# A change to a kernel

A Trainium2 kernel in raw Bass. Each change is traced through the code before it is run; then its result is given, and at the end why.

## The inputs

From the reference program:

~~~python
D_MODEL = 1024
BATCH = 1
SEQ = 512
DEPTH = 1
CHUNK = 64
Q_BLOCK = 128
FOX_HEADS = 8
FOX_HEAD_DIM = 64
FOX_WIDTH = FOX_HEADS * FOX_HEAD_DIM
GLA_HEADS = 4
GLA_KEY_DIM = 128
GLA_VAL_DIM = 256
GLA_QK_WIDTH = GLA_HEADS * GLA_KEY_DIM
GLA_V_WIDTH = GLA_HEADS * GLA_VAL_DIM
GLA_GATE_RANK = 16
GLA_GATE_TEMP = 16.0
GLA_NORM_EPS = 1e-5
PEER_HEADS = 8
PEER_N_KEYS = 128
PEER_N_EXPERTS = PEER_N_KEYS * PEER_N_KEYS
PEER_QUERY_DIM = 256
PEER_HALF = PEER_QUERY_DIM // 2
PEER_TOPK = 16
PEER_TOKEN_BLOCK = 128
ALPHA = (2.0 * DEPTH) ** 0.25
BETA = (8.0 * DEPTH) ** -0.25
LN_EPS = 1e-5
IN_SPLIT_SIZES = (FOX_WIDTH, FOX_WIDTH, FOX_WIDTH, FOX_HEADS,
                  GLA_QK_WIDTH, GLA_QK_WIDTH, GLA_V_WIDTH, GLA_V_WIDTH, GLA_GATE_RANK,
                  D_MODEL, D_MODEL)
IN_WIDTH = sum(IN_SPLIT_SIZES)
IN_SPLIT_POINTS = tuple(int(v) for v in np.cumsum(IN_SPLIT_SIZES)[:-1])
kernel_name = "hybrid_fox_gla_peer_block"
_drawn_inputs = setup_inputs
def setup_inputs(seed: int = 0) -> dict:
    key = jax.random.key(seed)
    ks = jax.random.split(key, 17)
    f32 = jnp.float32
    nrm = lambda k, shape: jax.random.normal(k, shape, f32)
    L = DEPTH
    return {
        "x": nrm(ks[0], (BATCH, SEQ, D_MODEL)),
        "w_in": nrm(ks[1], (L, D_MODEL, IN_WIDTH)) * D_MODEL ** -0.5,
        "fox_f_bias": 3.0 + 0.5 * nrm(ks[2], (L, FOX_HEADS)),
        "gla_gate_up": nrm(ks[3], (L, GLA_GATE_RANK, GLA_QK_WIDTH)) * GLA_GATE_RANK ** -0.5,
        "gla_gate_bias": 0.1 * nrm(ks[4], (L, GLA_QK_WIDTH)),
        "gla_norm_gain": 1.0 + 0.02 * nrm(ks[5], (L, GLA_HEADS, GLA_VAL_DIM)),
        "w_out_fox": nrm(ks[6], (L, FOX_WIDTH, D_MODEL)) * FOX_WIDTH ** -0.5,
        "w_out_gla": nrm(ks[7], (L, GLA_V_WIDTH, D_MODEL)) * GLA_V_WIDTH ** -0.5,
        "w_out": nrm(ks[8], (L, D_MODEL, D_MODEL)) * (D_MODEL ** -0.5 * BETA),
        "ln1_gain": 1.0 + 0.02 * nrm(ks[9], (L, D_MODEL)),
        "ln1_bias": 0.02 * nrm(ks[10], (L, D_MODEL)),
        "peer_w_query": nrm(ks[11], (L, D_MODEL, PEER_HEADS, PEER_QUERY_DIM)) * D_MODEL ** -0.5,
        "peer_sub_keys": nrm(ks[12], (L, PEER_HEADS, 2, PEER_N_KEYS, PEER_HALF)) * PEER_HALF ** -0.5,
        "peer_expert_u": nrm(ks[13], (L, PEER_N_EXPERTS, D_MODEL)) * D_MODEL ** -0.5,
        "peer_expert_v": nrm(ks[14], (L, PEER_N_EXPERTS, D_MODEL)) * BETA,
        "ln2_gain": 1.0 + 0.02 * nrm(ks[15], (L, D_MODEL)),
        "ln2_bias": 0.02 * nrm(ks[16], (L, D_MODEL)),
    }
def setup_inputs(seed=0):
    import zlib
    import numpy as np
    out = dict(_drawn_inputs(seed))
    spreads = {}
    factors = {'gla_norm_gain': 3.729, 'ln2_gain': 2.862, 'ln2_bias': 2.858}
    for name, (base, spread) in spreads.items():
        noise = np.random.default_rng([zlib.crc32(name.encode()), seed]).standard_normal(out[name].shape)
        drawn = base * np.exp(spread * noise) if base else spread * noise
        out[name] = __import__('jax').numpy.asarray(drawn.astype(out[name].dtype))
    for name, factor in factors.items():
        out[name] = (out[name] * factor).astype(out[name].dtype)
    return out
~~~

## The kernel

This version passes the check below. Parts that the changes do not touch are left out, as marked.

~~~python
from contextlib import ExitStack
import concourse.bass as bass
from concourse import mybir
ALU = mybir.AluOpType
ACT = mybir.ActivationFunctionType
AX = mybir.AxisListType
F32 = mybir.dt.float32
F32R = mybir.dt.float32r
BF16 = mybir.dt.bfloat16
U32 = mybir.dt.uint32
P = 128
D = 1024
S = 512
KC = D // P
# ... lines 15 to 23 left out
NKEY = 128
TOPK = 16
HP = 2 * PH
# ... lines 27 to 30 left out
QW = 1024
RING = 8
STAGE = 4
# ... lines 34 to 38 left out
DENSE = TB - 1
# ... lines 40 to 54 left out
CHUNK_PICKS = 8
FIRST_PICK = 6
LAST_PICK = 122
LN_FIRST = 123
TAIL_TILES = 5
# ... lines 60 to 69 stand in the diff
          ln1_gain, ln1_bias, ln2_gain, ln2_bias, keysT, expert_uT, expert_v, out):
    gate_dram = nc.dram_tensor("gate_scratch", [NKEY, P, ND], F32, kind="Internal").ap()
    act_dram = nc.dram_tensor("activation_scratch", [NKEY, P, S], F32, kind="Internal").ap()
    with ExitStack() as ctx:
        origin = (nc.sbuf_base + 127) // 128 * 128
        ctx.enter_context(nc.sbuf_tensor("arena", [P, (411 * KIB // 2 + 128) // 4], F32))
        def at(name, shape, dt, kib):
            return nc.alloc_sbuf_tensor_at(name, shape, dt, offset=origin + int(kib * KIB))
        stage = at("stage", [P, STAGE, QW], F32, 0)
        w_hi = at("w_hi", [P, RING, QW], F32R, 16)
        w_lo = at("w_lo", [P, RING, QW], F32R, 48)
        x_hi = at("x_hi", [P, KC, S], F32R, 80)
        x_lo = at("x_lo", [P, KC, S], F32R, 96)
        Q = 112
# ... lines 84 to 120 left out
        top_i = at("top_i", [P, TB, HP, TOPK], U32, Q + 40)
        keys = at("keys", [P, HP, NKEY], F32, Q + 52)
        score = at("score", [P, SC_SLOTS, TB, NKEY], F32, Q + 60)
        pairs = at("pairs", [P, PH, NCAND], F32, Q + 68)
        cand = at("cand", [P, PH, TOPK * TOPK], F32, Q + 68)
# ... lines 126 to 131 stand in the diff
        wt_lo = at("wt_lo", [P, WT, ND], F32R, Q + 69)
        ln_g2 = at("ln_g2", [P, D], F32, 80)
        ln_b2 = at("ln_b2", [P, D], F32, 84)
        E = Q + 80
        ident = at("ident", [P, P], F32, E)
# ... lines 137 to 139 left out
        iota_n = at("iota_n", [P, NKEY], F32, E + 1.5)
# ... lines 141 to 162 left out
        act_out = [at("act_out_a", [P, S], F32, Q + 56), at("act_out_b", [P, S], F32, Q + 58)]
# ... lines 164 to 179 left out
        bank = [ctx.enter_context(nc.psum_tensor(f"bank{i}", [P, 512], F32)) for i in range(8)]
# ... lines 181 to 183 left out
        def sem(name):
            return ctx.enter_context(nc.semaphore(name))
        landed = [sem(f"landed{i}") for i in range(STAGE)]
        hi_done, split_done, quarter_used = sem("hi_done"), sem("split_done"), sem("quarter_used")
        const_made, pool_step = sem("const_made"), sem("pool_step")
        xt_in = [sem(f"xt_in{i}") for i in range(5)]
        small_in, gate_up_in, bias_in, gla_gain_in, gain_in = sem("small_in"), sem("gate_up_in"), sem("bias_in"), sem("gla_gain_in"), sem("gain_in")
        xt_hi, xt_split = sem("xt_hi"), sem("xt_split")
        sel_made, sel_ready = sem("sel_made"), sem("sel_ready")
        small_done, glr_ready, ff_ready, cum_ready = sem("small_done"), sem("glr_ready"), sem("ff_ready"), sem("cum_ready")
        aux_done, proj_evac = sem("aux_done"), sem("proj_evac")
        la_ready, kdec_ready = sem("la_ready"), sem("kdec_ready")
        warm_made = sem("warm_made")
        ind_made, tot_turned, etot_ready = sem("ind_made"), sem("tot_turned"), sem("etot_ready")
        z_parts, later_ready, la_hi_done, la_split = sem("z_parts"), sem("later_ready"), sem("la_hi_done"), sem("la_split")
        fill_done, fill_evac = sem("fill_done"), sem("fill_evac")
        fox_logits, fox_max, fox_exp, fox_norm = sem("fox_logits"), sem("fox_max"), sem("fox_exp"), sem("fox_norm")
        fox_turned, fox_pT, fox_pv, fox_hi, fox_split = sem("fox_turned"), sem("fox_pT"), sem("fox_pv"), sem("fox_hi"), sem("fox_split")
        kv_done, state_done, o_read, o_evac = sem("kv_done"), sem("state_done"), sem("o_read"), sem("o_evac")
        rms_sqrt, silu_ready, o_gated = sem("rms_sqrt"), sem("silu_ready"), sem("o_gated")
        wout_done = sem("wout_done")
        oT_done, oT_hi, oT_split = sem("oT_done"), sem("oT_hi"), sem("oT_split")
        sig_ready, merged, m_hi_done, m_split = sem("sig_ready"), sem("merged"), sem("m_hi_done"), sem("m_split")
        x_in, ln_var, ln_sqrt, x1_ready, acc_ready = sem("x_in"), sem("ln_var"), sem("ln_sqrt"), sem("x1_ready"), sem("acc_ready")
        x1T_done, x1T_hi, x1T_split = sem("x1T_done"), sem("x1T_hi"), sem("x1T_split")
        q_evac, keys_in = sem("q_evac"), sem("keys_in")
        q_part, q_tokens, q_turned = sem("q_part"), sem("q_tokens"), sem("q_turned")
        sc_done, sc_evac, first_done = sem("sc_done"), sem("sc_evac"), sem("first_done")
        best_ready, gate_exp, eidx_ready = sem("best_ready"), sem("gate_exp"), sem("eidx_ready")
        zeros_made, zero_filled, scat_ready = sem("zeros_made"), sem("zero_filled"), sem("scat_ready")
        scattered = [sem(f"scattered{b}") for b in range(DENSE)]
        gathered = [sem(f"gathered{i}") for i in range(GATHER)]
        act_got = [sem(f"act_got{i}") for i in range(NPICK // CHUNK_PICKS)]
        picked, value_split = sem("picked"), sem("value_split")
        act_written = [sem("act_written_a"), sem("act_written_b")]
        gates_in = [sem(f"gates_in{i}") for i in range(UNITS_HELD)]
        act_in = [sem(f"act_in{i}") for i in range(UNITS_HELD)]
        gelu_done, wt_mul, wt_hi_done, wt_done = sem("gelu_done"), sem("wt_mul"), sem("wt_hi_done"), sem("wt_done")
# ... lines 222 to 227 stand in the diff
        first_query = first_wout + 8
        first_expert = first_query + HP
        first_value = first_expert + NKEY
        X_PIECES = [0, 1, 2, 4, 6, 8]
        PT_UNITS = ["fq", "fk", "z", "fv", "sfx", "tot"]
# ... lines 233 to 237 left out
        first_fill = 4 * STREAMED.index("gk")
        def fill_quarters_used(halves):
            used = 0
            for h in range(halves):
# ... lines 242 to 244 left out
                elif r == TB - 1:
                    used += 2
            return used
        def wait_fill(eng, p):
            name, r = FILL[p]
            if name == "gq":
                eng.wait_ge(quarter_used, first_fill + 4 + r + 1)
            elif r == TB - 1:
                eng.wait_ge(quarter_used, 4 * STREAMED.index(name) + 4)
            else:
                eng.wait_ge(fill_done, sum(q != "gq" and rr < TB - 1 for q, rr in FILL[:p + 1]))
# ... lines 256 to 261 left out
            return c + 1 if c < Q_LATE else c + 2
        def wait_product(eng, name, r):
            if name in AUX:
                eng.wait_ge(aux_done, 4 * AUX.index(name) + r + 1)
            else:
                by_column = name in ("fq", "fk", "gq")
# ... lines 268 to 277 stand in the diff
            def load(n, src, width=QW):
                if n >= STAGE:
                    wait_split(sp, n - STAGE)
                sp.dma_start(stage[:, n % STAGE, 0:width], src).then_inc(landed[n % STAGE], 16)
            def load_x(j):
                k = slice(X_PIECES[j], X_PIECES[j + 1])
                sp.dma_start(xT_raw[:, k, :], xT[:, k, :]).then_inc(xt_in[j], 16)
            def zero_fill(f):
                if f == 0:
                    sp.wait_ge(zeros_made, 1)
                u = NKEY * ND // P // FILLS
# ... lines 289 to 294 left out
            for n in range(first_expert):
# ... lines 296 to 319 left out
        def _(pool):
            steps = [0]
            def step(ins):
                steps[0] += 1
                ins.then_inc(pool_step, 1)
                pool.wait_ge(pool_step, steps[0])
# ... lines 326 to 348 left out
            def split_low(n, slot, width):
                pool.wait_ge(hi_done, n + 1)
                nc.gpsimd.tensor_tensor(w_lo[:, slot, 0:width], stage[:, slot % STAGE, 0:width],
                                        w_hi[:, slot, 0:width], ALU.subtract).then_inc(split_done, 1)
# ... lines 353 to 360 left out
            for n in range(1, first_expert):
# ... lines 362 to 368 left out
                fox = first_merge <= n < first_wout and (n - first_merge) % 4 == 3
# ... lines 370 to 386 left out
            def scatter_head(b, h):
# ... lines 388 to 391 left out
                for k in range(h * HEAD_PICKS, (h + 1) * HEAD_PICKS):
                    due = tiles_due(cells_sent[0])
                    if cells_sent[0] == 0 or due > tiles_due(cells_sent[0] - 1):
                        pool.wait_ge(quarter_used, first_expert + due)
# ... lines 396 to 408 left out
            pool.wait_ge(quarter_used, first_value)
            for k in range(4):
                gather_row(k)
            for parity in range(2):
                pool.wait_ge(act_written[parity], 16 * NKEY // 2)
# ... lines 414 to 416 left out
            for k in range(4, NPICK):
                gather_row(k)
                while acts_due < min(NPICK, 2 * k, k + 2 * CHUNK_PICKS):
                    gather_act(acts_due)
                    acts_due += 1
# ... lines 422 to 429 stand in the diff
            def columns(dst, a_hi, a_lo, kc=KC):
                n = quarter[0]
                pe.wait_ge(split_done, n + 1)
                s = n % RING
                for k in range(kc):
                    c = slice(k * P, (k + 1) * P)
                    ins = mm3(dst, w_hi[:, s, c], w_lo[:, s, c], a_hi[:, k, :], a_lo[:, k, :], k == 0, k == kc - 1)
                quarter[0] += 1
                return ins.then_inc(quarter_used, 1)
            def rows(dsts, a_hi, a_lo):
                for q in range(4):
                    n = quarter[0]
                    pe.wait_ge(split_done, n + 1)
                    s = n % RING
                    for kk in range(2):
                        k = 2 * q + kk
                        c = slice(kk * 512, kk * 512 + 512)
                        for t in range(TB):
                            r = slice(t * P, (t + 1) * P)
                            ins = mm3(dsts[t][:], a_hi[:, k, r], a_lo[:, k, r], w_hi[:, s, c], w_lo[:, s, c],
                                      k == 0, k == KC - 1)
                    ins.then_inc(quarter_used, 1)
# ... lines 452 to 457 left out
            for k in range(3):
                pe.wait_ge(xt_in[X_PIECES.index(k)], 16)
# ... lines 460 to 465 left out
            ins.then_inc(quarter_used, 1)
            quarter[0] += 1
            for k in range(3, KC):
                if k in X_PIECES:
                    pe.wait_ge(xt_in[X_PIECES.index(k)], 16)
                ins = mm(bank[7][0:SMALL, :], small_sb[:, k, :], xT_raw[:, k, :], start=False, stop=(k == KC - 1))
            ins.then_inc(small_done, 1)
            for u, name in enumerate(PT_UNITS):
# ... lines 474 to 487 left out
                elif name == "sfx":
                    pe.wait_ge(later_ready, 1)
                    for t in range(TB):
                        pe.wait_ge(la_split, t + 1)
                        mm(b[t][:], later_r[:], la_lo[:, t, :], start=True, stop=False)
                        mm(b[t][:], later_r[:], la_hi[:, t, :], start=False, stop=True).then_inc(aux_done, 1)
# ... lines 494 to 503 left out
            pe.wait_ge(proj_evac, 4 * PT_UNITS.index("sfx") + 3)
            def fill(i, quarters=range(4)):
                p, half = divmod(i, 2)
                name, r = FILL[p]
                dst = fill_bank[p]
                opens = half == 0 and quarters[0] == 0
# ... lines 510 to 662 left out
            for t in range(1, TB):
                for half in range(2):
                    for k in range(KC):
# ... lines 666 to 668 left out
                        if t == TB - 1 and k % 2 == 1:
                            ins.then_inc(quarter_used, 1)
# ... lines 671 to 691 left out
            ins.then_inc(quarter_used, Q_LATE)
            quarter[0] += Q_LATE
            pe.wait_ge(keys_in, 16)
            def key_scores(c, blocks):
                ts = range(TB) if blocks is None else range(blocks)
# ... lines 697 to 700 left out
            for c in range(Q_LATE, HP):
# ... lines 702 to 712 left out
                else:
                    if c == Q_LATE + 1:
                        pe.wait_ge(q_evac, Q_LATE + 2)
                        for j in range(Q_LATE):
                            ins = mm(bank[7][:, j * P:(j + 1) * P], qT[:, j, DENSE * P:S], keys[:, j, :], start=True, stop=True)
# ... lines 718 to 724 left out
            def score_tile(tile):
                n = first_expert + tile
                s = n % RING
                wait_split(pe, n)
                if tile >= 2:
                    pe.wait_ge(gelu_done, tile - 1)
# ... lines 731 to 739 stand in the diff
                s, w = n % RING, v % WT
                r, c = slice((b - 1) * P, b * P), slice(half * 512, half * 512 + 512)
                return mm3(bank[2 * b + half][:], wt_hi[:, w, r], wt_lo[:, w, r], w_hi[:, s, c], w_lo[:, s, c],
                           v == 0, v == NKEY - 1)
            for v in range(NKEY - TAIL_TILES):
# ... lines 745 to 749 left out
                ins.then_inc(quarter_used, 1)
            for v in range(NKEY - TAIL_TILES, NKEY):
                wait_split(pe, first_value + v)
            pe.wait_ge(wt_done, NKEY)
            for b in range(1, TB):
                for half in range(2):
                    for v in range(NKEY - TAIL_TILES, NKEY):
# ... lines 757 to 759 left out
        def _(sc):
            act_f = nc.scalar.activation
            steps = [0]
            def step(ins):
                steps[0] += 1
                ins.then_inc(act_step, 1)
                sc.wait_ge(act_step, steps[0])
            next_hi = [0]
            def round_quarter(n, slot, width, land, free):
                sc.wait_ge(landed[slot % STAGE], land)
                if free is not None:
                    sc.wait_ge(quarter_used, free)
                act_f(w_hi[:, slot, 0:width], stage[:, slot % STAGE, 0:width], ACT.Copy).then_inc(hi_done, 1)
# ... lines 773 to 780 stand in the diff
            sc.dma_start(gate_up_sb[GRANK:GRANK + 1, :], gate_bias).then_inc(gate_up_in, 16)
            sc.dma_start(f_bias, fox_f_bias.rearrange("a h -> h a")).then_inc(bias_in, 16)
            for k in range(KC):
                if k == 2:
                    ahead(0)
                if k in X_PIECES:
                    sc.wait_ge(xt_in[X_PIECES.index(k)], 16)
                act_f(x_hi[:, k, :], xT_raw[:, k, :], ACT.Copy).then_inc(xt_hi, 1)
            ahead(3)
            sc.wait_ge(const_made, 1)
            act_f(later_r[:], later[:], ACT.Copy).then_inc(later_ready, 1)
            sc.wait_ge(small_done, 1)
            act_f(glrT[0:GRANK, :], bank[7][32:32 + GRANK, :], ACT.Copy).then_inc(glr_ready, 1)
# ... lines 794 to 798 left out
            for u, name in enumerate(PT_UNITS):
                if name == "z":
                    sc.wait_ge(sel_made, 1)
                    act_f(head_sel[:], head_sel_raw[:], ACT.Copy).then_inc(sel_ready, 1)
                if name == "fv":
                    act_f(tmp[:, 0, 0:1], eps_col, ACT.Exp)
                for r in range(4):
# ... lines 806 to 812 left out
                    if name == "fq":
                        if r == 0:
                            sc.wait_ge(xt_split, KC)
                        act_f(fqT[:, r, :], b[:], ACT.Copy, scale=FD ** -0.5).then_inc(proj_evac, 1)
                    elif name == "fk":
                        act_f(fkT[:, r, :], b[:], ACT.Copy).then_inc(proj_evac, 1)
                    elif name == "fv":
                        act_f(fv[:, r, :], b[:], ACT.Copy).then_inc(proj_evac, 1)
                    elif name == "z" and r % 2 == 1:
# ... lines 822 to 831 left out
                        if r == 3:
                            for t in range(TB):
                                sc.wait_ge(la_ready, t + 1)
                                act_f(la_hi[:, t, :], la[:, t, :], ACT.Copy).then_inc(la_hi_done, 1)
# ... lines 836 to 842 left out
            def evac_fill(p):
                name, r = FILL[p]
                wait_fill(sc, p)
                if name == "gq":
                    act_f(gqT[:, r, :], fill_bank[p][:], ACT.Copy, scale=GK ** -0.5).then_inc(fill_evac, 1)
                elif name == "gg0":
                    act_f(silu_a[:, r, :], fill_bank[p][:], ACT.Silu).then_inc(fill_evac, 1)
                else:
# ... lines 851 to 853 left out
                    act_f(gv[:, r, c:c + 512], fill_bank[p][:], ACT.Copy).then_inc(fill_evac, 1)
            for i in range(NS + 5):
# ... lines 856 to 865 left out
                if i == 3:
                    sc.wait_ge(tot_turned, 1)
                    act_f(tiny[:, 80:80 + GH * NCH], bank[6][:, 0:GH * NCH], ACT.Copy).then_inc(etot_ready, 1)
# ... lines 869 to 925 left out
            sc.wait_ge(quarter_used, first_wout)
# ... lines 927 to 932 left out
            def round_x1(t):
                for half in range(2):
                    sc.wait_ge(x1T_done, 2 * t + half + 1)
                    act_f(x_hi[:, 4 * half:4 * half + 4, t * P:(t + 1) * P],
                          bank[2 * t + half][:].rearrange("p (k t) -> p k t", k=4), ACT.Copy).then_inc(x1T_hi, 1)
# ... lines 938 to 946 left out
            def evac_scores(e):
                sc.wait_ge(sc_done, e)
                if e <= Q_LATE:
                    act_f(score[:, e - 1, 0:DENSE, :], score_bank[e - 1][:, 0:ND].rearrange("p (t n) -> p t n", t=DENSE),
                          ACT.Copy).then_inc(sc_evac, 1)
                elif e == Q_LATE + 1:
                    act_f(score[:, :, DENSE, :], bank[7][:].rearrange("p (c n) -> p c n", c=Q_LATE),
                          ACT.Copy).then_inc(sc_evac, 1)
                else:
                    c = e - 2
                    sc.wait_ge(first_done, max(score_event(c - SC_SLOTS), Q_LATE + 1))
                    act_f(score[:, c % SC_SLOTS, :, :], score_bank[c][:].rearrange("p (t n) -> p t n", t=TB),
                          ACT.Copy).then_inc(sc_evac, 1)
            for c in range(Q_LATE):
                sc.wait_ge(q_part, c + 1)
                act_f(qT[:, c, 0:ND], bank[c][:, 0:ND], ACT.Copy).then_inc(q_evac, 1)
# ... lines 963 to 965 left out
            sc.wait_ge(quarter_used, first_query + Q_LATE)
            act_f(tmp[:, 0, 0:Q_LATE * P], bank[7][:, 0:Q_LATE * P], ACT.Copy).then_inc(q_tokens, 1)
            for c in range(Q_LATE, HP):
                ahead(first_query + c + 5)
                if c == Q_LATE + 1:
                    sc.wait_ge(q_turned, 1)
                    act_f(qT[:, 0:Q_LATE, DENSE * P:S], bank[0][:, 0:Q_LATE * P].rearrange("p (c n) -> p c n", c=Q_LATE),
                          ACT.Copy).then_inc(q_evac, 1)
# ... lines 974 to 977 left out
                sc.wait_ge(quarter_used, first_query + c + 1)
                if c >= Q_SLOTS:
                    sc.wait_ge(sc_done, score_event(c - Q_SLOTS) if c >= Q_SLOTS + Q_LATE else Q_LATE + 1)
                act_f(qT[:, c % Q_SLOTS, :], q_bank[c][:], ACT.Copy).then_inc(q_evac, 1)
# ... lines 982 to 989 left out
            def gelu_tile(t):
                sc.wait_ge(quarter_used, first_expert + t + 1)
                if t >= 2:
                    sc.wait_ge(act_written[t % 2], 16 * (t // 2))
                act_f(act_out[t % 2][:], bank[t % 2][:], ACT.Gelu).then_inc(gelu_done, 1)
            def store_tile(t):
                sc.wait_ge(gelu_done, t + 1)
                sc.dma_start(act_dram[t], act_out[t % 2][:]).then_inc(act_written[t % 2], 16)
            def load_acts(u):
                for parity in range(2):
                    sc.wait_ge(act_written[parity], 16 * (2 * u + 2))
# ... lines 1001 to 1005 left out
                        sc.wait_ge(scattered[b], 16 * NPICK)
                sc.dma_start(gates[u % UNITS_HELD][:], gate_dram[UNIT * u:UNIT * u + UNIT].rearrange("c p t -> p c t")
                             ).then_inc(gates_in[u % UNITS_HELD], 16)
            def round_weight(v):
                sc.wait_ge(wt_mul, v + 1)
# ... lines 1011 to 1017 stand in the diff
                    round_weight(0)
# ... lines 1019 to 1025 stand in the diff
                    load_gates(0)
                    load_gates(1)
            load_acts(2)
            load_gates(2)
            for half in range(2):
                act_f(bank[half][:], x1[:, DENSE, half * 512:half * 512 + 512], ACT.Copy, scale=ALPHA).then_inc(acc_ready, 1)
# ... lines 1032 to 1034 left out
            for v in range(1, NKEY):
                round_weight(v)
                if v + 3 < NKEY:
                    ahead(first_value + v + 3)
# ... lines 1039 to 1051 left out
        def _(dve):
            v = nc.vector
            steps = [0]
            def step(ins):
                steps[0] += 1
                ins.then_inc(dve_step, 1)
                dve.wait_ge(dve_step, steps[0])
            v.memset(warm[:], 1.0).then_inc(warm_made, 1)
            for k in range(KC):
                dve.wait_ge(xt_hi, k + 1)
                v.tensor_tensor(x_lo[:, k, :], xT_raw[:, k, :], x_hi[:, k, :], ALU.subtract).then_inc(xt_split, 1)
                if k == 1:
                    dve.wait_ge(hi_done, 1)
                    v.tensor_tensor(w_lo[:, 0, :], stage[:, 0, :], w_hi[:, 0, :], ALU.subtract).then_inc(split_done, 1)
# ... lines 1066 to 1074 left out
            v.tensor_tensor(cum_parts[32:32 + FH, :], cum[:], cum_parts[0:FH, :], ALU.subtract).then_inc(cum_ready, 1)
# ... lines 1076 to 1083 left out
            for parts, raw, doubled in ((glr_parts, glrT, 64), (up_parts, gate_up_sb, 32)):
# ... lines 1085 to 1088 left out
                v.tensor_tensor(parts[rest:rest + GRANK + 1, :], raw[:], parts[0:GRANK + 1, :],
                                ALU.subtract).then_inc(z_parts, 1)
            for r in range(TB):
                dve.wait_ge(proj_evac, 8 + r + 1)
                v.scalar_tensor_tensor(out=la[:, r, :], in0=la[:, r, :], scalar=0.0, in1=tmp[:, r % 2, :],
                                       op0=ALU.min, op1=ALU.subtract).then_inc(la_ready, 1)
            for r in range(TB):
                dve.wait_ge(la_hi_done, r + 1)
                v.tensor_tensor(la_lo[:, r, :], la[:, r, :], la_hi[:, r, :], ALU.subtract).then_inc(la_split, 1)
            NS = FH * TB
            for i in range(NS + 5):
                r = (i - FILL_LAG) // 2
                if i % 2 == 0 and 0 <= r < TB:
                    dve.wait_ge(proj_evac, 4 * PT_UNITS.index("sfx") + r + 1)
# ... lines 1103 to 1130 left out
            for r in range(NCH // 2):
                for h in range(GH):
                    dve.wait_ge(kv_done, 4 * (2 * r + h // 2) + 4)
                    for a in range(2):
# ... lines 1135 to 1140 left out
                        else:
                            dve.wait_ge(state_done, n if a else n - 2 * GH + 2)
                            v.scalar_tensor_tensor(out=state[:, a, h, :], in0=state[:, 1 - a, h, :],
                                                   scalar=etot[:, h, 2 * r + a:2 * r + a + 1], in1=kv,
                                                   op0=ALU.mult, op1=ALU.add).then_inc(state_done, 1)
# ... lines 1146 to 1159 left out
            for k in range(KC):
                dve.wait_ge(oT_hi, k + 1)
                v.tensor_tensor(o_lo[:, k, :], bank[k][:], o_hi[:, k, :], ALU.subtract).then_inc(oT_split, 1)
            def split_merged(d):
                dve.wait_ge(m_hi_done, d + 1)
                v.tensor_tensor(m_lo_parts[d // 4][:, d % 4, :], sig_b[:, d % 2, :], m_hi[:, d, :],
                                ALU.subtract).then_inc(m_split, 1)
            for d in range(KC):
                b = bank[4 * (d % 2):4 * (d % 2) + 4]
                dve.wait_ge(sig_ready, 2 * d + 2)
                dve.wait_ge(quarter_used, first_merge + 4 * d + 4)
                v.tensor_tensor(sig_a[:, d % 2, :], sig_a[:, d % 2, :], b[3][:], ALU.mult)
                step(v.tensor_tensor(sig_b[:, d % 2, :], sig_b[:, d % 2, :], b[2][:], ALU.mult))
                v.tensor_tensor(sig_b[:, d % 2, :], sig_a[:, d % 2, :], sig_b[:, d % 2, :], ALU.add).then_inc(merged, 1)
# ... lines 1174 to 1181 left out
            def norm_apply(src, t, gain, bias, var, sqrt, done, parts=1):
# ... lines 1183 to 1187 left out
                for part in range(parts):
                    c = slice(part * D // parts, (part + 1) * D // parts)
                    v.scalar_tensor_tensor(out=src[:, c], in0=src[:, c], scalar=sd[:, t:t + 1], in1=bias[:, c],
                                           op0=ALU.mult, op1=ALU.add).then_inc(done, 1)
            def split_x1(t):
                for half in range(2):
                    dve.wait_ge(x1T_hi, 2 * t + half + 1)
                    k = slice(4 * half, 4 * half + 4)
                    v.tensor_tensor(x_lo[:, k, t * P:(t + 1) * P], bank[2 * t + half][:].rearrange("p (k t) -> p k t", k=4),
                                    x_hi[:, k, t * P:(t + 1) * P], ALU.subtract).then_inc(x1T_split, 1)
            dve.wait_ge(x_in, 16)
            dve.wait_ge(gain_in, 32)
            for t in range(TB):
                for half in range(2):
                    if t < TB - 1:
                        dve.wait_ge(wout_done, 2 * t + half + 1)
                    else:
                        dve.wait_ge(quarter_used, first_wout + 4 * half + 4)
# ... lines 1206 to 1216 left out
            def add_pick(k):
                dve.wait_ge(gathered[k % GATHER], 16 * (k // GATHER + 1))
                for half in range(2):
                    c = slice(half * 512, half * 512 + 512)
                    if k >= 1:
                        dve.wait_ge(picked, 2 * k - 1 + half)
                    v.scalar_tensor_tensor(out=acc0[:, c] if k == NPICK - 1 else bank[half][:], in0=gat[:, k % GATHER, c],
                                           scalar=weight[:, k:k + 1], in1=bank[half][:],
                                           op0=ALU.mult, op1=ALU.add).then_inc(picked, 1)
            def weigh_picks(c):
                r = slice(c * CHUNK_PICKS, (c + 1) * CHUNK_PICKS)
                dve.wait_ge(act_got[c], 16 * CHUNK_PICKS)
                step(v.tensor_tensor(weight[:, r], weight[:, r], g0[:, r], ALU.mult))
# ... lines 1230 to 1236 stand in the diff
                clock[0] += us
                while next_split[0] <= clock[0] / TILE_US + 3:
                    split_value(next_split[0])
                    next_split[0] += 1
                    clock[0] += 1.25
            def top16(vals, idx, src, rows_n):
                us = 0.2 * rows_n
                for a in range(rows_n):
                    ins = v.max(vals[:, a, 0:8], src[:, a, :])
                step(ins)
                passed(us)
                for a in range(rows_n):
                    ins = v.max_index(idx[:, a, 0:8], vals[:, a, 0:8], src[:, a, :])
                step(ins)
                passed(1.6 * us)
                for a in range(rows_n):
                    ins = v.match_replace(src[:, a, :], vals[:, a, 0:8], src[:, a, :], NEG_REPLACE)
                step(ins)
                passed(1.6 * us)
# ... lines 1256 to 1297 left out
            def second_level(t):
                top16(best, pos, pairs, PH)
                v.tensor_tensor(ijg[:, t % 2, 2, :].rearrange("p (h k) -> p h k", h=PH), best[:],
                                best[:, :, 0:1].broadcast_to(heads), ALU.subtract).then_inc(best_ready, 1)
# ... lines 1302 to 1326 left out
            def finish_gates(t):
# ... lines 1328 to 1332 left out
                dst = g0 if t == DENSE else scat_gate[:, t, :]
                step(v.tensor_tensor(dst.rearrange("p (h k) -> p h k", h=PH), gx, share, ALU.mult))
            def add_earlier_heads(t):
# ... lines 1336 to 1345 left out
                v.tensor_tensor(scat_gate[:, t, TOPK:NPICK], scat_gate[:, t, TOPK:NPICK], weight[:, TOPK:NPICK],
                                ALU.add).then_inc(scat_ready, 1)
            def cells(dst, t, width):
                step(v.tensor_scalar(spare[:], spare[:], float(width), float(t * P), ALU.mult, ALU.add))
                step(v.tensor_scalar(spare[:], spare[:], token[:], None, ALU.add))
                return v.tensor_copy(dst, spare[:])
            def expert_numbers(t):
                step(v.scalar_tensor_tensor(out=spare[:], in0=ijg[:, t % 2, 0, :], scalar=float(NKEY), in1=ijg[:, t % 2, 1, :],
                                            op0=ALU.mult, op1=ALU.add))
# ... lines 1355 to 1357 left out
            for t in range(TB):
# ... lines 1359 to 1362 left out
                finish_gates(t)
                if t < DENSE:
                    add_earlier_heads(t)
                    cells(scat_idx[:, t, :], t, ND).then_inc(scat_ready, 1)
                else:
# ... lines 1368 to 1374 stand in the diff
                if k == 0:
                    dve.wait_ge(gates_in[u % UNITS_HELD], 16 * (u // UNITS_HELD + 1))
                    dve.wait_ge(act_in[u % UNITS_HELD], 16 * (u // UNITS_HELD + 1))
                a = act[u % UNITS_HELD][:, k, :]
                v.tensor_tensor(a, a, gates[u % UNITS_HELD][:, k, :], ALU.mult).then_inc(wt_mul, 1)
            def weight_low(w):
                dve.wait_ge(wt_hi_done, w + 1)
                v.tensor_tensor(wt_lo[:, w % WT, :], act[w // UNIT % UNITS_HELD][:, w % UNIT, :], wt_hi[:, w % WT, :],
                                ALU.subtract).then_inc(wt_done, 1)
            split_value(NKEY)
            weigh(0)
            for tile in range(NKEY + 1, NKEY + 3):
                split_value(tile)
            for w in range(NKEY):
                if w + 1 < NKEY:
                    weigh(w + 1)
                weight_low(w)
                if w + 3 < NKEY and on_vector(NKEY + w + 3):
# ... lines 1393 to 1424 left out
    at = [sum(widths[:i]) for i in range(len(widths))]
# ... lines 1426 to 1465 left out
~~~

## The check

Each version is built for the chip and then run in the instruction-level simulator with its race detector on. The run must end, and the outputs must be finite and agree with the reference within bounds. A version can fail by a data race, a semaphore race, a deadlock, NaN or inf, wrong values, a read of memory that it has not written, or a refusal by the build. The simulator fills memory that was never written with NaN and refuses most reads of bytes that still belong to an earlier tile.

## Change 1, to the kernel above

~~~diff
--- before.py
+++ after.py
@@ -60,10 +60,17 @@
 WARM = 3
 FIRST_SCATTER = 13
 SLOW_CELLS = 150
+PAIR_FIRST, PAIRS = 56, 32
+PAIR_END = PAIR_FIRST + 2 * PAIRS
+COMBINE_AT = PAIR_FIRST - 4
+HALF = S // 2
+HK = KC // 2
 def picks_by(v):
     return max(0, min(NPICK, (v - FIRST_PICK + 1) * NPICK // (LAST_PICK - FIRST_PICK + 1)))
 def tiles_due(cell):
     return FIRST_SCATTER + min(cell, SLOW_CELLS) * 5 // 16 + max(0, cell - SLOW_CELLS) * 3 // 11
+def product_at(q, part):
+    return max(7 * q - 1, 0) if part == 0 else 7 * q + 7 if part == 6 else 7 * q + part
 def on_vector(tile):
     return tile >= POOL_TILES
 def build(nc, xT, x, mix_stream, fox_stream, small_w, fox_f_bias, gate_up, gate_bias, gla_gain,
@@ -126,6 +133,11 @@
         scat_idx = at("scat_idx", [P, DENSE, NPICK], U32, Q + 76)
         scat_gate = at("scat_gate", [P, DENSE, NPICK], F32, Q + 77.5)
         gat = at("gat", [P, GATHER, D], F32, 80)
+        mix_hi = [at(f"mix_hi{j}", [P, HK, HALF], F32R, Q + 20 + 8 * j) for j in range(4)]
+        mix_lo = [at(f"mix_lo{j}", [P, HK, HALF], F32R, Q + 24 + 8 * j) for j in range(4)]
+        x_part = [at(f"x_part{j}", [P, HK, HALF], F32, Q + 60 + 4 * j) for j in range(4)]
+        w_sum = at("w_sum", [P, 2, 4, 512], F32, Q + 60)
+        kept = at("kept", [P, 4, HALF], F32, Q + 52)
         gates = [at(f"gates{i}", [P, UNIT, ND], F32, q) for i, q in enumerate((Q + 20, Q + 26, Q + 44))]
         act = [at(f"act{i}", [P, UNIT, ND], F32, q) for i, q in enumerate((Q + 32, Q + 38, Q + 52))]
         wt_hi = at("wt_hi", [P, WT, ND], F32R, Q + 60)
@@ -222,6 +234,9 @@
         ffn_done = sem("ffn_done")
         ln2_in, ln2_var, ln2_sqrt, y_ready, y_out = sem("ln2_in"), sem("ln2_var"), sem("ln2_sqrt"), sem("y_ready"), sem("y_out")
         act_step, dve_step = sem("act_step"), sem("dve_step")
+        mix_made, mix_rounded, mix_split = sem("mix_made"), sem("mix_rounded"), sem("mix_split")
+        sum_made, part_hi, part_done = sem("sum_made"), sem("part_hi"), sem("part_done")
+        prod_done, kept_done, joined = sem("prod_done"), sem("kept_done"), sem("joined")
         n_proj = 9 * 4
         first_merge = n_proj
         first_wout = first_merge + 4 * KC
@@ -268,10 +283,16 @@
                 eng.wait_ge(quarter_used, 4 * STREAMED.index(name) + (r + 1 if by_column else 4))
         def wait_split(eng, n):
             tile = n - first_expert
-            if on_vector(tile):
-                eng.wait_ge(value_split, sum(on_vector(k) for k in range(tile + 1)))
+            if PAIR_FIRST <= tile < PAIR_END:
+                eng.wait_ge(part_done, 7 * ((tile - PAIR_FIRST) // 2 + 1))
+            elif on_vector(tile):
+                eng.wait_ge(value_split, sum(on_vector(k) and not PAIR_FIRST <= k < PAIR_END for k in range(tile + 1)))
             else:
                 eng.wait_ge(split_done, n + 1 - sum(on_vector(k) for k in range(tile + 1)))
+        def part_slot(q, part):
+            group = ((first_expert + PAIR_FIRST) // 4 + q) % 2
+            slot = 4 * group + part // 2
+            return slot, slice(part % 2 * 512, part % 2 * 512 + 512)
         block = ctx.enter_context(nc.Block())
         @block.sync
         def _(sp):
@@ -422,8 +443,10 @@
         @block.tensor
         def _(pe):
             mm, tr = nc.tensor.matmul, nc.tensor.transpose
-            def mm3(dst, l_hi, l_lo, r_hi, r_lo, first, last):
-                mm(dst, l_lo, r_hi, start=first, stop=False)
+            def mm3(dst, l_hi, l_lo, r_hi, r_lo, first, last, used_before=0):
+                ins = mm(dst, l_lo, r_hi, start=first, stop=False)
+                if used_before:
+                    ins.then_inc(quarter_used, used_before)
                 mm(dst, l_hi, r_lo, start=False, stop=False)
                 return mm(dst, l_hi, r_hi, start=False, stop=last)
             quarter = [0]
@@ -731,9 +754,53 @@
                 for c in range(KC):
                     w = slice(c * P, (c + 1) * P)
                     ins = mm3(bank[tile % 2][:], w_hi[:, s, w], w_lo[:, s, w], x_hi[:, c, :], x_lo[:, c, :],
-                              c == 0, c == KC - 1)
+                              c == 0, c == KC - 1, 2 if tile == PAIR_END and c == 0 else 0)
                 ins.then_inc(quarter_used, 1)
-            for tile in range(NKEY):
+            low, high = slice(0, HALF), slice(HALF, S)
+            moving = [(x_hi[:, 0:HK, low], x_lo[:, 0:HK, low]), (mix_hi[0], mix_lo[0]), (x_hi[:, HK:KC, low], x_lo[:, HK:KC, low]),
+                      (mix_hi[2], mix_lo[2]), (x_hi[:, HK:KC, high], x_lo[:, HK:KC, high]), (mix_hi[1], mix_lo[1]),
+                      (mix_hi[3], mix_lo[3])]
+            chain_bank, side_bank, last_bank = [bank[2], bank[3]], [bank[4], bank[5]], [bank[6], bank[7]]
+            def product(q, part, dst, opens):
+                slot, half = part_slot(q, part)
+                pe.wait_ge(part_done, 7 * q + part + 1)
+                b_hi, b_lo = moving[part]
+                for k in range(HK):
+                    c = slice(half.start + k * P, half.start + (k + 1) * P)
+                    for w, m in ((w_lo, b_hi), (w_hi, b_lo), (w_hi, b_hi)):
+                        first = opens and k == 0 and w is w_lo
+                        ins = mm(dst[:, 0:HALF], w[:, slot, c], m[:, k, :], start=first,
+                                 stop=k == HK - 1 and w is w_hi and m is b_hi, skip_group_check=not opens)
+                        if part == 1 and q >= 1 and first:
+                            ins.then_inc(quarter_used, 2)
+                return ins.then_inc(prod_done, 1)
+            def first_product(q):
+                if q >= 2:
+                    pe.wait_ge(gelu_done, PAIR_FIRST + 2 * (q - 1))
+                product(q, 0, chain_bank[q % 2], True)
+            def pair_products(q):
+                chain, side, last = chain_bank[q % 2], side_bank[q % 2], last_bank[q % 2]
+                if q >= 2:
+                    pe.wait_ge(joined, 3 * (q - 2) + 2)
+                product(q, 1, last, True)
+                product(q, 2, side, True)
+                pe.wait_ge(kept_done, 4 * q + 1)
+                product(q, 3, chain, False)
+                pe.wait_ge(kept_done, 4 * q + 2)
+                product(q, 4, last, False)
+                pe.wait_ge(kept_done, 4 * q + 3)
+                product(q, 5, chain, False)
+                if q + 1 < PAIRS:
+                    first_product(q + 1)
+                pe.wait_ge(kept_done, 4 * q + 4)
+                product(q, 6, chain, False)
+            for tile in range(PAIR_FIRST):
+                score_tile(tile)
+            pe.wait_ge(mix_split, 4)
+            first_product(0)
+            for q in range(PAIRS):
+                pair_products(q)
+            for tile in range(PAIR_END, NKEY):
                 score_tile(tile)
             def value_part(v, b, half):
                 n = first_value + v
@@ -773,8 +840,15 @@
             def ahead(n):
                 for m in range(next_hi[0], n + 1):
                     fox = first_merge <= m < first_wout and (m - first_merge) % 4 == 3
-                    round_quarter(m, m % RING, 512 if fox else QW, 16 * (m // STAGE + 1),
-                                  m - RING + 1 if m >= RING else None)
+                    tile = m - first_expert
+                    free = m - RING + 1 if m >= RING else None
+                    if PAIR_FIRST <= tile < PAIR_END:
+                        continue
+                    if PAIR_END <= tile < PAIR_END + 4:
+                        free = first_expert + PAIR_END - 2
+                    elif PAIR_END + 4 <= tile < PAIR_END + 8:
+                        free = first_expert + PAIR_END
+                    round_quarter(m, m % RING, 512 if fox else QW, 16 * (m // STAGE + 1), free)
                 next_hi[0] = max(next_hi[0], n + 1)
             sc.dma_start(small_sb[:], small_w).then_inc(small_in, 16)
             sc.dma_start(gate_up_sb[0:GRANK, :], gate_up).then_inc(gate_up_in, 16)
@@ -1011,7 +1085,68 @@
                 if v >= WT:
                     sc.wait_ge(quarter_used, first_value + v - WT + 1)
                 act_f(wt_hi[:, v % WT, :], act[v // UNIT % UNITS_HELD][:, v % UNIT, :], ACT.Copy).then_inc(wt_hi_done, 1)
+            def round_part(q, part):
+                n = first_expert + PAIR_FIRST + 2 * q + (part == 6)
+                slot, half = part_slot(q, part)
+                if q >= 2:
+                    sc.wait_ge(prod_done, product_at(q - 2, part) + 1)
+                else:
+                    sc.wait_ge(quarter_used, first_expert + PAIR_FIRST - 4 + 4 * q)
+                if part in (0, 2, 6):
+                    sc.wait_ge(landed[n % STAGE], 16 * (n // STAGE + 1))
+                    src = stage[:, n % STAGE, 0:512] if part == 0 else stage[:, n % STAGE, 512:1024]
+                else:
+                    made = (1, 3, 4, 5).index(part)
+                    sc.wait_ge(sum_made, 4 * q + made + 1)
+                    src = w_sum[:, q % 2, made, :]
+                act_f(w_hi[:, slot, half], src, ACT.Copy).then_inc(part_hi, 1)
+            def keep(q, which):
+                part, b = ((0, bank[2 + q % 2]), (1, bank[6 + q % 2]), (3, bank[2 + q % 2]), (5, bank[2 + q % 2]))[which]
+                sc.wait_ge(prod_done, product_at(q, part) + 1)
+                if q >= 1:
+                    sc.wait_ge(joined, 3 * (q - 1) + (1, 3, 2, 3)[which])
+                act_f(kept[:, which, :], b[:, 0:HALF], ACT.Copy).then_inc(kept_done, 1)
+            def gelu_first(q):
+                sc.wait_ge(joined, 3 * q + 2)
+                act_f(act_out[0][:], act_out[0][:], ACT.Gelu).then_inc(gelu_done, 1)
+            def gelu_second(q):
+                t = PAIR_FIRST + 2 * q + 1
+                sc.wait_ge(prod_done, product_at(q, 6) + (1 if q + 1 < PAIRS else 0))
+                sc.wait_ge(act_written[1], 16 * (t // 2))
+                act_f(act_out[1][:, 0:HALF], bank[2 + q % 2][:, 0:HALF], ACT.Gelu)
+                sc.wait_ge(joined, 3 * q + 3)
+                act_f(act_out[1][:, HALF:S], act_out[1][:, HALF:S], ACT.Gelu).then_inc(gelu_done, 1)
+            def scalar_pair(q):
+                more = q + 1 < PAIRS
+                if more:
+                    round_part(q + 1, 0)
+                    round_part(q + 1, 1)
+                keep(q, 1)
+                if more:
+                    round_part(q + 1, 2)
+                    round_part(q + 1, 3)
+                keep(q, 2)
+                if more:
+                    round_part(q + 1, 4)
+                gelu_first(q)
+                store_tile(PAIR_FIRST + 2 * q)
+                if more:
+                    round_part(q + 1, 5)
+                keep(q, 3)
+                if more:
+                    round_part(q + 1, 6)
+                    keep(q + 1, 0)
+                else:
+                    ahead(first_expert + PAIR_END + 3)
+                gelu_second(q)
+                store_tile(PAIR_FIRST + 2 * q + 1)
             for t in range(NKEY):
+                if PAIR_FIRST <= t < PAIR_END:
+                    if t == PAIR_FIRST:
+                        keep(0, 0)
+                    if (t - PAIR_FIRST) % 2 == 0:
+                        scalar_pair((t - PAIR_FIRST) // 2)
+                    continue
                 if t in EXP_AT:
                     exp_gates(EXP_AT[t])
                 if t == NKEY - 1:
@@ -1019,7 +1154,15 @@
                 gelu_tile(t)
                 ahead(first_expert + t + 4)
                 store_tile(t)
+                if t == COMBINE_AT:
+                    for j in range(4):
+                        sc.wait_ge(mix_made, 4)
+                        act_f(mix_hi[j][:], x_part[j][:], ACT.Copy).then_inc(mix_rounded, 1)
+                if t == PAIR_FIRST - 2:
+                    for part in range(7):
+                        round_part(0, part)
                 if t == NKEY - 8:
+                    sc.wait_ge(quarter_used, first_expert + PAIR_END)
                     load_acts(0)
                     load_acts(1)
                 if t == NKEY - 4:
@@ -1230,7 +1373,7 @@
             clock, next_split = [FIRST_BEST_US], [POOL_TILES]
             def split_value(tile):
                 n = first_expert + tile
-                dve.wait_ge(hi_done, n + 1)
+                dve.wait_ge(hi_done, n + 1 - (2 * PAIRS if tile >= PAIR_END else 0))
                 v.tensor_tensor(w_lo[:, n % RING, :], stage[:, n % STAGE, :], w_hi[:, n % RING, :],
                                 ALU.subtract).then_inc(value_split, 1)
             def passed(us):
@@ -1368,7 +1511,84 @@
                     v.tensor_copy(eidx[:], spare[:])
                     cells(aidx[:], t, S).then_inc(eidx_ready, 1)
                 passed(3.0)
-            for tile in range(next_split[0], NKEY):
+            def combine_tokens():
+                low, high = slice(0, HALF), slice(HALF, S)
+                for j, (ks, ts) in enumerate(((slice(0, HK), low), (slice(0, HK), high), (slice(HK, KC), high), (slice(HK, KC), low))):
+                    ins = v.tensor_tensor(x_part[j][:], x_hi[:, ks, ts], x_lo[:, ks, ts], ALU.add)
+                    if j == 3:
+                        step(ins)
+                    passed(1.25)
+                step(v.tensor_tensor(x_part[0][:], x_part[1][:], x_part[0][:], ALU.subtract))
+                passed(1.25)
+                step(v.tensor_tensor(x_part[1][:], x_part[2][:], x_part[1][:], ALU.subtract))
+                passed(1.25)
+                step(v.tensor_tensor(x_part[2][:], x_part[2][:], x_part[0][:], ALU.subtract))
+                passed(1.25)
+                v.tensor_tensor(x_part[3][:], x_part[3][:], x_part[2][:], ALU.subtract).then_inc(mix_made, 4)
+            def weight_sums(q):
+                n = first_expert + PAIR_FIRST + 2 * q
+                a, b = stage[:, n % STAGE, :], stage[:, (n + 1) % STAGE, :]
+                sums = w_sum[:, q % 2, :, :]
+                dve.wait_ge(landed[n % STAGE], 16 * (n // STAGE + 1))
+                dve.wait_ge(landed[(n + 1) % STAGE], 16 * ((n + 1) // STAGE + 1))
+                v.tensor_tensor(sums[:, 0, :], b[:, 0:512], b[:, 512:1024], ALU.add).then_inc(sum_made, 1)
+                dve.wait_ge(sum_made, 4 * q + 1)
+                v.tensor_tensor(sums[:, 1, :], sums[:, 0, :], a[:, 0:512], ALU.subtract).then_inc(sum_made, 1)
+                dve.wait_ge(sum_made, 4 * q + 2)
+                v.tensor_tensor(sums[:, 2, :], a[:, 512:1024], sums[:, 1, :], ALU.subtract).then_inc(sum_made, 1)
+                v.tensor_tensor(sums[:, 3, :], a[:, 0:512], b[:, 0:512], ALU.subtract).then_inc(sum_made, 1)
+            def part_low(q, part):
+                n = first_expert + PAIR_FIRST + 2 * q + (part == 6)
+                slot, half = part_slot(q, part)
+                if part in (0, 2, 6):
+                    src = stage[:, n % STAGE, 0:512] if part == 0 else stage[:, n % STAGE, 512:1024]
+                else:
+                    src = w_sum[:, q % 2, (1, 3, 4, 5).index(part), :]
+                dve.wait_ge(part_hi, 7 * q + part + 1)
+                v.tensor_tensor(w_lo[:, slot, half], src, w_hi[:, slot, half], ALU.subtract).then_inc(part_done, 1)
+            def join(q, which):
+                t = PAIR_FIRST + 2 * q
+                if which == 0:
+                    dve.wait_ge(prod_done, product_at(q, 2) + 1)
+                    dve.wait_ge(kept_done, 4 * q + 1)
+                    dve.wait_ge(act_written[0], 16 * (t // 2))
+                    v.tensor_tensor(act_out[0][:, 0:HALF], bank[4 + q % 2][:, 0:HALF], kept[:, 0, :], ALU.add).then_inc(joined, 1)
+                elif which == 1:
+                    dve.wait_ge(prod_done, product_at(q, 4) + 1)
+                    dve.wait_ge(kept_done, 4 * q + 3)
+                    v.tensor_tensor(act_out[0][:, HALF:S], bank[6 + q % 2][:, 0:HALF], kept[:, 2, :], ALU.add).then_inc(joined, 1)
+                else:
+                    dve.wait_ge(kept_done, 4 * q + 4)
+                    dve.wait_ge(act_written[1], 16 * (t // 2))
+                    v.tensor_tensor(act_out[1][:, HALF:S], kept[:, 3, :], kept[:, 1, :], ALU.add).then_inc(joined, 1)
+            combine_tokens()
+            for tile in range(next_split[0], PAIR_FIRST):
+                split_value(tile)
+            for j in range(4):
+                dve.wait_ge(mix_rounded, j + 1)
+                v.tensor_tensor(mix_lo[j][:], x_part[j][:], mix_hi[j][:], ALU.subtract).then_inc(mix_split, 1)
+            dve.wait_ge(mix_split, 4)
+            weight_sums(0)
+            for part in range(7):
+                part_low(0, part)
+            for q in range(PAIRS):
+                more = q + 1 < PAIRS
+                if more:
+                    weight_sums(q + 1)
+                    part_low(q + 1, 0)
+                    part_low(q + 1, 1)
+                join(q, 0)
+                if more:
+                    part_low(q + 1, 2)
+                    part_low(q + 1, 3)
+                join(q, 1)
+                if more:
+                    part_low(q + 1, 4)
+                    part_low(q + 1, 5)
+                join(q, 2)
+                if more:
+                    part_low(q + 1, 6)
+            for tile in range(PAIR_END, NKEY):
                 split_value(tile)
             def weigh(w):
                 u, k = divmod(w, UNIT)
~~~

### Trace

1. Hunks in order.
- Constants: `PAIR_FIRST=56`, `PAIRS=32`, so `PAIR_END=120`, `COMBINE_AT=52`; `product_at` gives an issue index.
- Buffers, in KiB past Q: `mix_hi/mix_lo` 20–52, `kept` 52–56, `x_part` and `w_sum` 60–76.
- Nine semaphores; `wait_split` gets a pair branch; `part_slot` maps parts to ring halves.
- `mm3` may increment `quarter_used` on its first matmul.
- PE: tiles 56–119 become 32 pairs of seven products in banks 2–7.
- ACT: `ahead` skips pair tiles; `round_part`, `keep`, two gelus, stores; mixing at t=52, seven roundings at t=54; one wait at t=120.
- DVE: `split_value` offset of 64, `combine_tokens`, `weight_sums`, `part_low`, `join`.

2. Algebra. With A11, A12 = halves of a and A21, A22 = halves of b, the sums are S1=A21+A22, S2=S1−A11, S4=A12−S2, S3=A11−A21. `combine_tokens` yields T1=B12−B11, T3=B22−B12, T2=B22−T1 and B21−T2=−T4. Parts 0–6 are therefore P1, P5, P2, P6, P3, P7, −P4. The chain bank goes P1, P1+P6, +P7, −P4, which is C21. The last bank is P5+P3. `join` 0 gives P2+P1=C11; `join` 1 gives P5+P3+U2=C12; `join` 2 gives U3+P5=C22. All four match Winograd's form. The extra adds are few, and hi/lo splitting is kept, so rounding growth is small.

3. `product_at`. Issue order for q=0 is 0..5 → indices 0..5, then (1,0) → 6, (0,6) → 7. The function gives 0, 1..5, 7 and 7·1−1=6. For q=1: 8..12, (2,0)=13, (1,6)=14. At q=31 there is no next product, so (31,6) has index 223 while the function says 224. Would `gelu_second` hang? It waits for `product_at + 0` = 224 increments there, exactly the total. `round_part` uses q−2 ≤ 29 and never meets the odd case.

4. Ring slots. first_expert = 36+32+8+16 = 92; (92+56)//4 = 37, so q=0 uses slots 4–7. Their last users are n=140..143, tiles 48–51; the wait `first_expert + PAIR_FIRST - 4` is 92+52, meaning tile 51 finished. q=1 uses 0–3, tiles 52–55, and waits for 92+56. Later pairs wait for the same part of q−2. After the pairs, tiles 120–123 (n=212..215) take slots 4–7, last used by q=30; free = 92+118. That value arrives at the first matmul of product (31,1), after (30,6); matmuls complete in program order. Tiles 124–127 need 92+120, supplied by tile 120's first matmul. The increments total 31·2+2=64.

5. Counts with pair tiles missing. `hi_done` loses 64, and `split_value` subtracts `2 * PAIRS` from tile 120 on. `value_split` omits pair tiles in `wait_split`. `ahead` at t=55 moves `next_hi` past tile 59 by `continue`; the call in the last pair skips to 120. A load into a pair tile's stage slot waits for `part_done` of 7 per pair, and each `part_low` follows its `part_hi`, so ACT and DVE reads of both tiles are finished.

6. PSUM. Does product 3 overwrite P1 before ACT copies it? `pe.wait_ge(kept_done, 4 * q + 1)` holds it; products 4, 5, 6 have 4q+2, 4q+3, 4q+4. ACT's keeps run in order 0,1,2,3, so these numbers name the right copies. Reuse of the chain bank at q≥2 waits for `gelu_done` 56+2(q−1), reached by `gelu_second(q-2)`. Side and last reuse wait for `joined` 3(q−2)+2, both DVE readers. No start flag falls in between, so bits stay set and accumulation continues, per the Trainium skill's PSUM page. Each `join` has at most one PSUM input.

7. `kept` reuse: slot 0 is read by join 0, slot 1 by join 2, slot 2 by join 1, slot 3 by join 2; the tuple (1,3,2,3) matches. `act_out[0]` is overwritten only after `act_written[0]` reaches 16·(t//2), e.g. 16·28 at t=56 for even tiles 0..54. The odd buffer has the same on both engines. `gelu_second`'s first ACTIVATE has no increment; ScalarE's queue is strict FIFO, and the second one's increment gates the store.

8. DVE read-after-write. The DRAIN gives no visibility, as the Trainium skill's VectorE page warns. `weight_sums` waits for `sum_made` 4q+1 before using S1 and 4q+2 before S2. `combine_tokens` steps after the fourth sum and each difference. `part_low` comes behind `part_hi`, which waited for `sum_made`. `w_sum(q+1)` reuses the q−1 half after `part_low(q,6)`, later than all ACT reads of q−1.

9. Overlaid regions. `w_sum` covers `x_part`: all four `mix_rounded` waits and `dve.wait_ge(mix_split, 4)` precede `weight_sums(0)`. `mix` bytes meet `act` at Q+32 and `gates` at Q+20: loading at t=120 waits for 92+120, all pair products done. `load_acts(2)` covers `kept`, after `gelu_second(31)` saw `joined` 96. Occupants declared in omitted lines at Q+20..52 cannot be checked, though mixing waits behind DVE's selection through `mix_made`.

10. Deadlock trial. At t=52 ACT waits for `mix_made`; tiles through 55 are already rounded by `ahead` at t=51. At t=54 ACT rounds parts while DVE makes sums; loads 148 and 149 need only splits of tiles 52 and 53. A middle trip, q=10: ACT rounds (11,0),(11,1); DVE lowers both, joins 0; ACT keeps 1, rounds 2,3, keeps 2, rounds 4; DVE lowers 2,3, joins 1, which needs keep 2, before lowering 4; ACT's `gelu_first` needs that join only. Round 5 and keep 3 then free join 2, and round 6 frees `part_low(11,6)`. PE's (11,0) is ready before `keep(11,0)`. No cycle appears.

11. Could `passed` split tile 56 early, or `EXP_AT` hold a skipped tile? Either would hang. `TILE_US`, `FIRST_BEST_US` and `EXP_AT` are left out, so this stays undecided.

12. Weighing: no fault follows from printed lines. The riskiest new access is the refilling of the chain bank under ACT's copies, closed by `pe.wait_ge(kept_done, ...)` and the `gelu_done` wait in `first_product`. The remaining doubt is the hidden selection schedule. The forecast is a pass.

Verdict before the run: it passes the check (chance of passing: 82 in 100).

### Result

The version passed the check. It also gave the right result on a Trainium2 chip.

## Why change 1 passed

A near version deadlocked:

~~~text
DeadlockException: Deadlock detected!
simulate(): machine quiescent with 14 timeline(s) still parked — deadlock:
  Core 0: DVE waits for ACT, ACT waits for PE, PE waits for DVE.
  Core 0: DVE is stuck at I-20089 (TensorTensor, kernel.py:1373): hi_done (Sem104) is 152 and must be >= 213. ACT I-16426 (Activation, kernel.py:835) would add 1, but comes 3 instructions after I-16422, where ACT is stuck; 131 more instructions would add to it.
  Core 0: ACT is stuck at I-16422 (EventSemaphore, just before kernel.py:1064): quarter_used (Sem106) is 212 and
~~~

From that version to this one (the hunks that bear on the fault; 6 others are left out):

~~~diff
--- before.py
+++ after.py
@@ -1370,5 +1374,5 @@
             def split_value(tile):
                 n = first_expert + tile
-                dve.wait_ge(hi_done, n + 1)
+                dve.wait_ge(hi_done, n + 1 - (2 * PAIRS if tile >= PAIR_END else 0))
                 v.tensor_tensor(w_lo[:, n % RING, :], stage[:, n % STAGE, :], w_hi[:, n % RING, :],
                                 ALU.subtract).then_inc(value_split, 1)
~~~

Pair tiles are rounded by `round_part`, which increments `part_hi`; `ahead` passes them with `continue`. So `hi_done` never receives 64 increments, and a wait written as `n + 1` is too high for every tile from 120 on. The line that keeps it right is `dve.wait_ge(hi_done, n + 1 - (2 * PAIRS if tile >= PAIR_END else 0))`.

The near version has plain `n + 1`. Tile 120 is n = 92 + 120 = 212, hence "must be >= 213". ACT had rounded n = 0..147 and, in the last pair, 212..215: 148 + 4 = 152, the value printed. The next rounding comes after `gelu_tile(120)`, which by the code waits for `quarter_used` 213; the printed 212 fits, though the message is cut before its threshold, so that wait is likely the one. PE would supply 213 by finishing tile 120, whose split DVE is withholding: DVE, ACT, PE, as reported. The passing line asks for 149, which 152 already meets.

The rule is the code's own: a threshold must count only increments that are really issued.

`quarter_used` had its 64 pair increments in the near run: 92 + 56 + 64 = 212. In the printed code the last 2 come with tile 120's first matmul, behind `wait_split`, so a stop there would show 210; the near version must issue them elsewhere, in hunks left out. The passing version gave a correct result on a Trainium2 chip too.

The trace in hindsight. The forecast was right. Step 5 decided it: it saw that "`hi_done` loses 64" and that `split_value` subtracts `2 * PAIRS`, which is exactly what the near version lacks. Step 4's ring and `quarter_used` counts recount correctly.

Step 8 is false in "steps after the fourth sum and each difference": three of the four differences are stepped; the last raises `mix_made` by 4.

Step 12 named the chain bank as the riskiest access, while the near fault was a semaphore count. Step 11 rested on the left-out `TILE_US`, `FIRST_BEST_US` and `EXP_AT`, and step 9 on undisclosed occupants of Q+20 to Q+52; the pass settles both for this build and run.

To carry over. When a change moves some loop trips to another semaphore, recompute every threshold derived from the trip index on the old one, at the first trip after the moved range.
